# A change to a kernel

A Trainium2 kernel in raw Bass. Each change is traced through the code before it is run; then its result is given, and at the end why.

## The inputs

From the reference program:

~~~python
D_MODEL = 1024
BATCH = 1
SEQ = 256
DEPTH = 2
N_MIXERS = 4
F32 = jnp.float32
ROPE_THETA = 10000.0
DEEPNORM_ALPHA = (2.0 * DEPTH) ** 0.25
DEEPNORM_BETA = (8.0 * DEPTH) ** -0.25
LN_EPS = 1e-5
NEG_INF = -1e30
D_FF = ((8 * D_MODEL + 3 * 256 - 1) // (3 * 256)) * 256
RWKV_HEAD_DIM = 64
RWKV_HEADS = D_MODEL // RWKV_HEAD_DIM
RWKV_LORA_DECAY = 64
RWKV_LORA_ICLR = 64
RWKV_LORA_GATE = 128
RWKV_GN_EPS = 64e-5
GDN_HEAD_DIM = 128
GDN_HEADS = D_MODEL // GDN_HEAD_DIM
GDN_CONV = 4
GDN_CHUNK = 64
GDN_QKV = 3 * GDN_HEADS * GDN_HEAD_DIM
GDN_PROJ = 4 * GDN_HEADS * GDN_HEAD_DIM + 2 * GDN_HEADS
DIFF_HEADS = 8
DIFF_HEAD_DIM = D_MODEL // (2 * DIFF_HEADS)
ATTN_Q_BLOCK = 128
SWA_HEAD_DIM = 64
SWA_Q_HEADS = D_MODEL // SWA_HEAD_DIM
SWA_KV_HEADS = SWA_Q_HEADS // 8
SWA_WINDOW = 128
SWA_QKV = (SWA_Q_HEADS + 2 * SWA_KV_HEADS) * SWA_HEAD_DIM
N_META = 16
BLOCK = 128
SSD_HEADS = 8
SSD_HEAD_DIM = 64
SSD_D = SSD_HEADS * SSD_HEAD_DIM
SSD_GROUPS = 2
SSD_STATE = 64
def setup_inputs(seed=0):
    out = dict(first_inputs(seed))
    for name, value in second_inputs(seed + 1).items():
        if name != "x":
            out[name + "_2"] = value
    return out
def setup_inputs(seed=0):
    import zlib
    import numpy as np
    out = dict(_drawn_inputs(seed))
    spreads = {}
    factors = {'rwkv_w1': 8.0,
     'rwkv_w2': 8.0,
     'rwkv_a0': 5.752,
     'rwkv_k_k': 4.178,
     'rwkv_gn_g': 8.0,
     'rwkv_gn_b': 8.0,
     'gdn_norm_g': 8.0,
     'conv_b_2': 6.205,
     'd_skip_2': 8.0,
     'ssd_norm_g_2': 7.804,
     'fox_f_b_2': 27.984,
     'mla_q_norm_g_2': 8.0,
     'mla_kv_norm_g_2': 8.0}
    for name, (base, spread) in spreads.items():
        noise = np.random.default_rng([zlib.crc32(name.encode()), seed]).standard_normal(out[name].shape)
        drawn = base * np.exp(spread * noise) if base else spread * noise
        out[name] = jnp.asarray(drawn.astype(out[name].dtype))
    for name, factor in factors.items():
        out[name] = (out[name] * factor).astype(out[name].dtype)
    return out
~~~

## The kernel

This version passes the check below. Parts that the changes do not touch are left out, as marked.

~~~python
from contextlib import ExitStack
import numpy as np
import concourse.bass as bass
from concourse import mybir
ALU = mybir.AluOpType
ACT = mybir.ActivationFunctionType
F32 = mybir.dt.float32
F32R = mybir.dt.float32r
AX_X = mybir.AxisListType.X
P = 128
D = 1024
DT = D // P
SEQ = 256
META = 16
TALL = META + SEQ
# ... lines 16 to 20 left out
RING = 5
HIGHS = 3
# ... lines 23 to 26 left out
BANKS = 8
PIECES = [(0, 1), (0, 0)] + [(0, q) for q in range(2, 6)] + [(1, q) for q in range(6)]
FIRST = 2
PIECE_SLABS = 4
ADA_SLABS = len(PIECES) * PIECE_SLABS
# ... lines 32 to 90 left out
def low_by_vector_engine(q):
    n = max(i for i in range(len(STAGES)) if STAGE_AT[i] <= q)
    return STAGES[n] == "ffn" and HIGHS <= q - STAGE_AT[n] < HIGHS + FT
def param_columns():
    cols, at = {}, 0
    def add(name, n):
        nonlocal at
        cols[name] = at
        at += n
# ... lines 100 to 123 left out
    cols["_n"] = at
    return cols
def constants():
    parts, cols, at = [], {}, 0
    def add(name, a):
        nonlocal at
# ... lines 130 to 132 left out
        cols[name] = at
        at += a.shape[1]
# ... lines 135 to 157 left out
    add("half", np.stack([i < 64, i >= 64], 1))
# ... lines 159 to 165 left out
    cols["_n"] = at
    return cols, np.concatenate(parts, 1)
class Counts:
    def __init__(self):
        self.sent, self.taken, self.last = {}, {}, None
    def sig(self, sem):
        self.sent[sem] = self.sent.get(sem, 0) + 1
        self.last = (sem, self.sent[sem])
        return sem
    def nth(self, sem, n=1):
        self.taken[sem] = self.taken.get(sem, 0) + n
        return self.taken[sem]
def first_and_second_block(nc, stream, ada, params, consts, xin, cin, meta, out):
# ... lines 179 to 183 left out
    nv, na, ng = nc.vector, nc.scalar, nc.gpsimd
    with ExitStack() as ctx:
        def sb(name, shape):
            return ctx.enter_context(nc.sbuf_tensor(name, shape, F32))
        def sem(name):
            return ctx.enter_context(nc.semaphore(name))
        ring_at = -(-nc.sbuf_base // 32) * 32
        high_at = ring_at + 4 * RING * BLOCKS * P
        arena_at = high_at + 4 * HIGHS * BLOCKS * P
# ... lines 193 to 196 left out
        ring = over("ring", [P, RING, BLOCKS, P], F32, ring_at)
        ring_low = over("ring_low", [P, RING, BLOCKS, P], F32R, ring_at)
        high = over("high", [P, HIGHS, BLOCKS, P], F32R, high_at)
        ada_ring = over("ada_ring", [P, HIGHS, 2, D], F32, high_at)
# ... lines 201 to 207 left out
        cond = sb("cond", [P, DT])
        one = sb("one", [P, 1])
        acc = sb("acc", [P, 2, D])
# ... lines 211 to 214 left out
        silu_t = sb("silu_t", [P, 2, TALL])
# ... lines 216 to 224 left out
        bank = [ctx.enter_context(nc.psum_tensor(f"bank{b}", [P, 512], F32)) for b in range(BANKS)]
        slab_loaded = [sem(f"slab_loaded{s}") for s in range(RING)]
        slab_used = sem("slab_used")
        inputs_loaded, cond_loaded, consts_loaded = sem("inputs_loaded"), sem("cond_loaded"), sem("consts_loaded")
        ada_loaded = [sem(f"ada_loaded{n}") for n in range(HIGHS)]
        ada_used, first_piece, later_piece = sem("ada_used"), sem("first_piece"), sem("later_piece")
        piece_summed, ada_scaled = sem("piece_summed"), sem("ada_scaled")
        stored = sem("stored")
        high_ready = sem("weights_high_ready")
        low_by_gpsimd, low_by_vector = sem("weights_low_by_gpsimd"), sem("weights_low_by_vector")
        hidden_low = sem("hidden_low")
        input_low, meta_low, a2g = sem("input_low"), sem("meta_low"), sem("meta_high")
        output_ready = sem("output_ready")
        vstep, astep, pool_step = sem("vector_step"), sem("scalar_step"), sem("pool_step")
        full = {r: [sem(f"bank{b}_full_for_{r}") for b in range(BANKS)] for r in ("vector", "scalar")}
        full_for_vector, full_for_scalar = full["vector"], full["scalar"]
        free = {r: [sem(f"bank{b}_free_by_{r}") for b in range(BANKS)] for r in ("vector", "scalar")}
        cond_ready = sem("cond_ready")
        gate_full, silu_ready = sem("gate_full"), sem("silu_ready")
        up_full, hidden_ready = sem("up_full"), sem("hidden_ready")
        resid_ready = sem("resid_ready")
        centered, squared = sem("centered"), sem("squared")
        square_added, base_ready, sums_ready = sem("square_added"), sem("residual_base_ready"), sem("base_sums_ready")
        shift_ready, shift_squared = sem("shift_ready"), sem("shift_squared")
        var_ready, std_ready = sem("var_ready"), sem("std_ready")
        normed, input_high_ready = sem("normed"), sem("input_high_ready")
        lerp_ready, lerp_used = sem("lerp_ready"), sem("lerp_used")
# ... lines 252 to 257 stand in the diff
        def square_sums(T):
            return acc[:, 1, 0:T]
        def slot(i):
            return arena[:, i]
        def tl(i, j, T=SEQ, t0=0):
            return arena[:, i, j, t0:t0 + T]
        def pc(name, j=0, rows=P, width=1):
            return par[0:rows, PC[name] + j:PC[name] + j + width]
        def cm(name, w=P, off=0, rows=P, r0=0):
            return con[r0:rows, CC[name] + off:CC[name] + off + w]
# ... lines 268 to 281 left out
        DS = flat(8, 1536, 2048).rearrange("p (n f) -> p n f", n=4)
        XD = flat(6, 0, 1536).rearrange("p (n f) -> p n f", n=3)
        FV = flat(5, 4 * TALL, 4 * TALL + 768).rearrange("p (n f) -> p n f", n=3)
        MV = flat(3, 4 * TALL, 4 * TALL + 768).rearrange("p (n f) -> p n f", n=3)
        CB = flat(9, 0, 864).rearrange("p (g f) -> p g f", g=2)
        PKT = XX[:, :, :, :].rearrange("p a b f -> p (a b f)")[:, 0:864].rearrange("p (n f) -> p n f", n=2)
        def prob(h):
            return arena[:, 2, 4:7] if h % 2 else prob_even
        def decay_col(i, h, sn):
            return TC[0:sn, i, 12 + h:13 + h]
# ... lines 292 to 297 stand in the diff
        def _(sp):
            slabs = -(-len(M) // BLOCKS)
            def ada_slab(a):
                if a >= HIGHS:
                    sp.wait_ge(ada_used, a - HIGHS + 1)
                sp.dma_start(ada_ring[:, a % HIGHS], ada[a]).then_inc(ada_loaded[a % HIGHS], 16)
            def slab(s):
                if s >= RING:
                    sp.wait_ge(slab_used, s - RING + 1)
                sp.dma_start(ring[:, s % RING], stream[s]).then_inc(slab_loaded[s % RING], 16)
            sp.dma_start(cond[:, :], cin).then_inc(cond_loaded, 16)
            for a in range(HIGHS):
                ada_slab(a)
            for dst, src in ((par[:, :], params), (arena[:, XAS, :, META:TALL], xin), (arena[:, US, :, 0:META], meta)):
                sp.dma_start(dst, src).then_inc(inputs_loaded, 16)
            for a in range(HIGHS, FIRST * PIECE_SLABS):
                ada_slab(a)
            slab(0)
            sp.dma_start(con[:, :], consts).then_inc(consts_loaded, 16)
            for s in range(1, RING):
                slab(s)
            for s in range(RING, PROJ_SLABS + RING):
                slab(s)
                if s - RING < FIRST * PIECE_SLABS:
                    ada_slab(FIRST * PIECE_SLABS + s - RING)
            for a in range(2 * FIRST * PIECE_SLABS, ADA_SLABS):
                ada_slab(a)
            for s in range(PROJ_SLABS + RING, slabs):
                slab(s)
            for half in range(2):
                js = slice(4 * half, 4 * half + 4)
                sp.wait_ge(output_ready, 4 * half + 4)
                sp.dma_start(out[:, js], arena[:, US, js, META:TALL]).then_inc(stored, 16)
            sp.wait_ge(stored, 32)
        @block.tensor
        def _(eng):
            pe = Counts()
            prev = [None] * BANKS
            at, owed, given_back = [0], [], [0]
            def freed(b):
                r = prev[b] or "vector"
                n = pe.nth(free[r][b], 1 if prev[b] else 0)
                prev[b] = None
                return free[r][b], n
            def mm(o, l, r, start=True, stop_=True, hold=False):
                ins = nc.tensor.matmul(o, l, r, start=start, stop=stop_, skip_group_check=True)
                if owed and not hold:
                    ins.then_inc(owed.pop(0), 1)
                return ins
# ... lines 347 to 351 left out
            def closing(b, reader):
                prev[b] = reader
# ... lines 354 to 359 left out
            def w(key):
                while M[at[0]][0] == "pad":
                    at[0] += 1
                n = at[0]
                assert M[n] == key, (M[n], key)
                s = n // BLOCKS
                if n % BLOCKS == 0:
                    eng.wait_ge(slab_loaded[s % RING], 16 * (s // RING + 1))
                    left(s)
                at[0] += 1
                return ring[:, s % RING, n % BLOCKS, :]
            def split_block(key):
                while M[at[0]][0] == "pad":
                    at[0] += 1
                n = at[0]
# ... lines 375 to 384 left out
                at[0] += 1
                return high[:, q % HIGHS, n % BLOCKS, :], ring_low[:, s % RING, n % BLOCKS, :]
# ... lines 387 to 410 left out
            def project_by_parts(stage, name, layer, n_tiles, T, banks, reader, n0=0, freed_by=None):
                for n in range(n_tiles):
# ... lines 413 to 417 left out
                    prev[b] = freed_by or reader
            def project(name, layer, n_tiles, k_tiles, rhs, T, banks, reader, n0=0, ready=None, final=False, freed_by=None):
                for n in range(n_tiles):
                    b = banks[n % len(banks)]
                    eng.wait_ge(*freed(b))
                    for k in range(k_tiles):
                        if n == 0 and ready is not None:
                            eng.wait_ge(ready, pe.nth(ready))
# ... lines 426 to 429 left out
                    prev[b] = freed_by or reader
                if final:
                    prev[b] = None
# ... lines 433 to 470 left out
            def ffn(name_g, name_u, name_d, layer, T, up0):
# ... lines 472 to 500 left out
                left(at[0] // BLOCKS)
# ... lines 502 to 532 left out
                            if l < levels - 1:
                                mm(bank[2 + p][:, o:o + P], XX[:, u, 1], ZZ[:, u], True, True)
                            m = mm(bank[2 + p][:, o + P:o + 2 * P], ZZ[:, u], XX[:, u, 1], True, True, hold=u % 2)
                            if u % 2:
                                m.then_inc(told(2 + p, "vector"), 1)
            def sum_piece(n, b, ready):
                eng.wait_ge(ready, pe.nth(ready))
                eng.wait_ge(*freed(b))
                for f in range(DT):
                    m = mm(bank[b][:, f:f + 1], acc[:, n % 2, P * f:P * f + P], one[:, :], True, True, hold=f == 7)
# ... lines 543 to 550 stand in the diff
            project("rwkv_k", 0, 8, 8, L[0], SEQ, B4, "scalar", ready=lerp_ready)
            owed.append(lerp_used)
            eng.wait_ge(*freed(4))
            eng.wait_ge(*freed(5))
            for k in range(8):
                wk = w(("w1a1", 0, 0, k))
                eng.wait_ge(lerp_ready, pe.nth(lerp_ready))
                m = mm(bank[4][0:64, 0:SEQ], wk[:, 0:64], L[1](k), k == 0, k == 7, hold=k == 7)
                if k == 7:
                    m.then_inc(told(4, "scalar"), 1)
            owed.append(lerp_used)
            eng.wait_ge(lerp_ready, pe.nth(lerp_ready, 8))
            for k in range(8):
                wk = ring[:, ((at[0] - 8 + k) // BLOCKS) % RING, (at[0] - 8 + k) % BLOCKS, :]
# ... lines 565 to 576 left out
            project("rwkv_r", 0, 8, 8, L[1], SEQ, B4, "scalar", ready=lerp_ready)
            owed.append(lerp_used)
            project("rwkv_v", 0, 8, 8, L[0], SEQ, B4, "scalar", ready=lerp_ready)
            owed.append(lerp_used)
            project("g1", 0, 1, 8, L[1], SEQ, [4], "scalar", ready=lerp_ready, final=True)
            eng.wait_ge(a2p, pe.nth(a2p))
            project("g2", 0, 8, 1, lambda k: small[:, 1, 0:SEQ], SEQ, B4, "scalar", final=True)
            left(PROJ_SLABS)
            eng.wait_ge(consts_loaded, 16)
            eng.wait_ge(a2p, pe.nth(a2p))
            row_sums(9, 4, "vector", "hsel", 16)
            eng.wait_ge(v2p, pe.nth(v2p))
            row_sums(3, 5, "scalar", "hsel", 16)
            eng.wait_ge(v2p, pe.nth(v2p))
# ... lines 591 to 597 stand in the diff
                    ts = slice(P * tau, P * tau + P)
                    b = 4 + tau
                    eng.wait_ge(*freed(b))
                    for n, s in enumerate((8, 4, 6, 5)):
                        m = transpose_to(bank[b][:, P * n:P * n + P], arena[:, s, j, ts], hold=n == 3)
                        if n == 3:
                            m.then_inc(told(b, "scalar"), 1)
                for u in range(4):
                    tau, e = u // 2, u % 2
                    ts = slice(P * tau, P * tau + P)
                    b = 6 + e
                    eng.wait_ge(*freed(b))
                    rows = slice(64 * e, 64 * e + 64)
                    ra = arena[rows, 5:8:2, j, ts]
                    mm(bank[b][:, 0:256], arena[rows, 6, j, ts], ra, True, True)
                    mm(bank[b][:, 256:512], arena[rows, 4, j, ts], ra, True, True, hold=True).then_inc(closing(b, "vector"), 1)
                for p in range(2):
                    eng.wait_ge(v2p, pe.nth(v2p))
                    eng.wait_ge(*freed(2 + p))
                    for u in (2 * p, 2 * p + 1):
                        m = transpose_to(bank[2 + p][:, P * (u % 2):P * (u % 2) + P], XX[:, u, 1], hold=u % 2)
# ... lines 619 to 625 stand in the diff
                    b = 4 + tau
                    eng.wait_ge(*freed(b))
                    for e in range(2):
                        m = mm(bank[b][:, 64 * e:64 * e + 64], GM[:, 2 * tau + e, 256:384],
                               TOK[:, tau, 0, 64 * e:64 * e + 64], True, True, hold=e)
                        if e:
                            m.then_inc(told(b, "scalar"), 1)
                for tau in range(2):
                    eng.wait_ge(a2p, pe.nth(a2p))
                    b = 4 + tau
# ... lines 636 to 686 left out
                           tl(7, j)[:, 64 * c:64 * c + 64], True, True, hold=c == 3)
                    if c == 3:
                        m.then_inc(told(b, "vector"), 1)
            eng.wait_ge(v2p, pe.nth(v2p, 4))
            row_sums(5, 4, "scalar", "hsel", 16)
            eng.wait_ge(a2p, pe.nth(a2p))
            spread(small[0:16, 0, 0:SEQ], "hselT", 16, B4, told)
            eng.wait_ge(a2p, pe.nth(a2p))
            row_sums(3, 5, "vector", "hsel", 16)
            eng.wait_ge(v2p, pe.nth(v2p))
# ... lines 697 to 703 stand in the diff
            norm(SEQ)
            first_four("gdn", [("gdn_in", 0, n) for n in range(4)], SEQ, [told(b, "vector") for b in B4])
            prev[0:4] = ["scalar"] * 4
            eng.wait_ge(*freed(4))
            eng.wait_ge(*freed(5))
            w_high, w_low = split_block(("gdn_ba", 0, 0, 0))
            for k in range(8):
                c = slice(16 * k, 16 * k + 8)
                by_parts(bank[4][0:8, 0:SEQ], w_high[:, c], w_low[:, c], input_high("gdn", k, SEQ),
                         input_rest(k, SEQ), k == 0, k == 7, told(4, "scalar"))
# ... lines 714 to 719 left out
            left(-(-at[0] // BLOCKS))
# ... lines 721 to 821 left out
            QT = ((0, 128), (128, 128), (256, 16))
            def by_packed(o, lhs, rhs, hold):
                for i, (s0, sn) in enumerate(QT):
                    m = mm(o[:, s0:T], lhs(i, sn), rhs[0:sn, PK[i]:PK[i] + T - s0], i == 0, i == 2, hold=hold and i == 2)
                return m
            def mixer(l):
                first_four("mixer", [("mix_in", l, n) for n in range(4)], T, [told(b, "vector") for b in B4])
                prev[0:4] = ["scalar"] * 4
# ... lines 830 to 847 left out
                left(-(-at[0] // BLOCKS))
# ... lines 849 to 854 left out
                for i, (s0, sn) in enumerate(QT):
                    for n, row in enumerate((4, 5)):
                        o = 24 * i + 12 * n
                        m = transpose_to(bank[6][0:sn, o:o + 12], arena[0:12, 9, row, s0:s0 + sn], rows=12,
# ... lines 859 to 863 left out
                for i, (s0, sn) in enumerate(QT):
                    b = (2, 3, 6)[i]
                    eng.wait_ge(*freed(b))
                    for j in range(4):
                        m = transpose_to(bank[b][0:sn, P * j:P * j + P], tl(2, j, T)[:, s0:s0 + sn], hold=j == 3)
                        if j == 3:
                            m.then_inc(closing(b, "vector"), 1)
                for i, (s0, sn) in enumerate(QT):
                    b = (7, 0, 1)[i]
                    eng.wait_ge(*freed(b))
                    for n, (s, j) in enumerate(((4, 2), (4, 3), (5, 2), (5, 3))):
                        m = transpose_to(bank[b][0:sn, P * n:P * n + P], tl(s, j, T)[:, s0:s0 + sn], hold=n == 3)
                        if n == 3:
                            m.then_inc(closing(b, "scalar"), 1)
                for g in range(2):
                    for i, (s0, sn) in enumerate(QT):
# ... lines 880 to 882 left out
                        m = mm(bank[b][0:sn, o:o + T - s0], tl(8, 4 + g, T)[:, s0:s0 + sn],
                               tl(2, 5, T)[:, s0:T], True, True, hold=i != 1)
                        if i != 1:
                            m.then_inc(closing(b, "vector"), 1)
                def decays(h):
                    cum = arena[0:12, 9, 5]
                    for i, (s0, sn) in enumerate(QT):
# ... lines 890 to 892 left out
                        mm(bank[b][0:sn, o:o + T - s0], cm("sel12", sn, P * h, 12), cum[:, s0:T], True, False)
# ... lines 894 to 939 left out
                for h in range(8):
# ... lines 941 to 943 left out
                    for i, (q0, qn) in enumerate(QT):
                        for kb in range(i + 1):
                            k0, kn = QT[kb]
                            b, o = ((4, q0), (5, q0 - P), (5, 144))[kb]
                            m = transpose_to(bank[b][0:kn, o:o + qn], prob(h)[0:qn, i, k0:k0 + kn], rows=qn,
# ... lines 949 to 975 left out
        def _(eng):
            a = Counts()
            act = na.activation
            def norm(T, highs=()):
                act(cols[0:1, 61:62], one[0:1, :], ACT.Sqrt).then_inc(a.sig(astep), 1)
                for j in range(7):
# ... lines 982 to 984 left out
                    to = bank[1 + j % 2][:, 0:T] if j else square_sums(T)
                    act(to, tl(9, j, T), ACT.Square).then_inc(a.sig(squared), 1)
# ... lines 987 to 989 left out
                eng.wait_ge(centered, a.nth(centered))
                act(tl(9, 7, T), tl(9, 7, T), ACT.Square).then_inc(a.sig(squared), 1)
                eng.wait_ge(shift_ready, a.nth(shift_ready))
                act(small[:, 0, 0:T], small[:, 0, 0:T], ACT.Square).then_inc(a.sig(shift_squared), 1)
                eng.wait_ge(var_ready, a.nth(var_ready))
                act(small[:, 1, 0:T], small[:, 1, 0:T], ACT.Sqrt).then_inc(a.sig(std_ready), 1)
            def weights_high(q):
                s = HL[q]
                eng.wait_ge(slab_loaded[s % RING], 16 * (s // RING + 1))
# ... lines 999 to 1014 stand in the diff
                    eng.wait_ge(normed, a.nth(normed))
                    if n < len(STAGES):
                        act(input_high(STAGES[n], j, T), tl(9, j, T), ACT.Identity, bias=lnc[:, n, 1, j:j + 1],
                            scale=lnc[:, n, 0, j:j + 1]).then_inc(a.sig(signal), 1)
                        continue
                    act(tl(US, j, T, t0), tl(9, j, T), ACT.Identity, bias=lnc[:, n, 1, j:j + 1],
                             scale=lnc[:, n, 0, j:j + 1]).then_inc(a.sig(signal), 1)
            def ffn(n, T):
                q0 = STAGE_AT[n]
                weights_high(q0 + 2)
                weights_high(q0 + 3)
                for f in range(FT):
# ... lines 1027 to 1029 left out
                    act(silu_t[:, f % 2, 0:T], bank[2 * (f % 3)][:, 0:T], ACT.Silu).then_inc(a.sig(silu_ready), 1)
# ... lines 1031 to 1039 left out
            def copies(n_tiles, banks, dst, func=ACT.Copy, T=SEQ, last=None, **kw):
# ... lines 1041 to 1045 left out
            act(cond[:, :], cond[:, :], ACT.Silu).then_inc(a.sig(cond_ready), 1)
# ... lines 1047 to 1049 left out
            eng.wait_ge(full_for_scalar[4], a.nth(full_for_scalar[4]))
            act(small[0:64, 0, 0:SEQ], bank[4][0:64, 0:SEQ], ACT.Tanh).then_inc(a.sig(a2p), 1)
            eng.wait_ge(full_for_scalar[5], a.nth(full_for_scalar[5]))
            act(small[64:128, 0, 0:SEQ], bank[5][64:128, 0:SEQ], ACT.Copy).then_inc(a.sig(a2p), 1)
            for n in range(8):
                for half, dst in ((0, 5), (1, 6)):
                    b = 2 * (n % 2) + half
                    eng.wait_ge(full_for_scalar[b], a.nth(full_for_scalar[b]))
                    act(tl(dst, n), bank[b][:, 0:SEQ], ACT.Sigmoid, bias=pc("a0" if half else "w0", n)).then_inc(a.sig(free["scalar"][b]), 1)
            for n in range(8):
# ... lines 1060 to 1066 stand in the diff
            copies(8, B4, lambda n: tl(US, n, SEQ, META), last=a2v)
            eng.wait_ge(consts_loaded, 16)
            eng.wait_ge(v2a, a.nth(v2a))
            act(slot(9)[:, :, 0:SEQ], slot(2)[:, :, 0:SEQ], ACT.Square).then_inc(a.sig(a2p), 1)
            eng.wait_ge(v2a, a.nth(v2a))
            act(small[0:16, 2, 0:SEQ], small[0:16, 2, 0:SEQ], ACT.Sqrt).then_inc(a.sig(a2v), 1)
            eng.wait_ge(full_for_scalar[5], a.nth(full_for_scalar[5]))
            act(small[0:16, 1, 0:SEQ], bank[5][0:16, 0:SEQ], ACT.Copy).then_inc(a.sig(free["scalar"][5]), 1)
            eng.wait_ge(v2a, a.nth(v2a))
            act(slot(3)[:, :, 0:SEQ], slot(9)[:, :, 0:SEQ], ACT.Exp, scale=-DECAY_SCALE).then_inc(a.sig(a2v), 1)
            eng.wait_ge(v2a, a.nth(v2a))
# ... lines 1078 to 1091 stand in the diff
                    act(AZ[:, tau, :, 64:128], bank[b][:, 0:P].rearrange("p (n f) -> p n f", n=2), ACT.Copy).then_inc(a.sig(a2p), 1)
                for tau in range(2):
# ... lines 1094 to 1107 stand in the diff
            ffn(0, SEQ)
            norm(SEQ, next_highs(1)), norm_out(1, SEQ)
            weights_high(STAGE_AT[1] + 2)
            rows8 = lambda n, T=SEQ, r=8: arena[0:r, 9, n, 0:T]
            eng.wait_ge(v2a, a.nth(v2a))
            def soft(r, T, alog):
                act(rows8(2, T, r), rows8(1, T, r), ACT.Abs).then_inc(a.sig(astep), 1)
                eng.wait_ge(*a.last)
                act(cols[0:r, 48:49], pc(alog, rows=r), ACT.Exp).then_inc(a.sig(astep), 1)
                act(rows8(2, T, r), rows8(2, T, r), ACT.Exp, scale=-1.0).then_inc(a.sig(a2v), 1)
            for n in range(24):
                b = n % 4
                if n == 3:
                    eng.wait_ge(full_for_scalar[4], a.nth(full_for_scalar[4]))
                    act(rows8(0), bank[4][0:8, 0:SEQ], ACT.Sigmoid).then_inc(a.sig(astep), 1)
                    eng.wait_ge(full_for_scalar[5], a.nth(full_for_scalar[5]))
                    act(rows8(1), bank[5][0:8, 0:SEQ], ACT.Identity, bias=pc("gdn_dtb", rows=8)).then_inc(a.sig(astep), 1)
# ... lines 1125 to 1128 left out
                if n % 2 == 0:
                    weights_high(STAGE_AT[1] + HIGHS + n // 2)
            eng.wait_ge(*a.last)
            act(slot(8)[:, :, 0:SEQ], slot(2)[:, :, 0:SEQ], ACT.Square).then_inc(a.sig(astep), 1)
            act(slot(3)[:, :, 0:SEQ], slot(4)[:, :, 0:SEQ], ACT.Square).then_inc(a.sig(a2p), 1)
            for n in range(24, 32):
# ... lines 1135 to 1137 left out
                if n % 2 == 0 and HIGHS + n // 2 < STAGE_SLABS["gdn"]:
                    weights_high(STAGE_AT[1] + HIGHS + n // 2)
            eng.wait_ge(v2a, a.nth(v2a))
            act(small[0:8, 2, 0:SEQ], small[0:8, 2, 0:SEQ], ACT.Sqrt).then_inc(a.sig(astep), 1)
            act(small[0:8, 1, 0:SEQ], small[0:8, 1, 0:SEQ], ACT.Sqrt).then_inc(a.sig(a2v), 1)
            act(rows8(5, P), rows8(4, P), ACT.Exp, scale=-1.0, bias=rows8(4)[:, P - 1:P]).then_inc(a.sig(a2p), 1)
            for hp in range(4):
# ... lines 1145 to 1147 left out
                for u in range(4):
                    c, h = u % 2, 2 * hp + u // 2
                    act(DC[:, u], bank[6][:, P * u:P * u + P], ACT.Exp, bias=cols[:, 16 + 8 * c + h:17 + 8 * c + h]).then_inc(a.sig(a2p if u == 3 else astep), 1)
                for hh in range(2):
# ... lines 1152 to 1154 left out
                    for n, col in enumerate((h, 8 + h, 32 + h)):
                        act(TOK[:, hh, n], bank[b][:, P * n:P * n + P], ACT.Copy, scale=cols[:, col:col + 1]).then_inc(a.sig(a2p if hh and n == 2 else a2v if not hh and n == 0 else astep), 1)
                both = lambda b: bank[b][:, 0:2 * P].rearrange("p (n f) -> p n f", n=2)
                eng.wait_ge(full_for_scalar[4], a.nth(full_for_scalar[4]))
                act(AZ[:, :, 0], both(4), ACT.Copy).then_inc(a.sig(a2p), 1)
                eng.wait_ge(full_for_scalar[5], a.nth(full_for_scalar[5]))
                act(ZZ[:, 0:4:2], both(5), ACT.Copy).then_inc(a.sig(a2p), 1)
                eng.wait_ge(full_for_scalar[7], a.nth(full_for_scalar[7]))
                act(ZZ[:, 1:4:2], both(7), ACT.Copy).then_inc(a.sig(a2p), 1)
                eng.wait_ge(full_for_scalar[4], a.nth(full_for_scalar[4]))
                act(arena[:, 7, 2 * hp:2 * hp + 2, 0:SEQ], bank[4][:, :].rearrange("p (n f) -> p n f", n=2), ACT.Copy).then_inc(a.sig(free["scalar"][4]), 1)
# ... lines 1166 to 1172 left out
            act(input_parts["ffn"][:, :, 0:META], arena[:, US, :, 0:META], ACT.Copy).then_inc(a.sig(a2g), 1)
            norm(SEQ, next_highs(3)), norm_out(3, SEQ)
            T = TALL
            QT = ((0, 128), (128, 128), (256, 16))
            def mixer(l):
                weights_high(STAGE_AT[4 + 3 * l] + 2)
                eng.wait_ge(v2a, a.nth(v2a))
                for n in range(6):
                    b = n % 4
                    if n == 3:
                        eng.wait_ge(full_for_scalar[4], a.nth(full_for_scalar[4]))
                        act(rows8(1, T, 12), bank[4][0:12, 0:T], ACT.Identity, bias=cols[0:12, 50:51], scale=cm("sign12", 1, 0, 12)).then_inc(a.sig(astep), 1)
# ... lines 1185 to 1188 left out
                    if n % 2 == 0:
                        weights_high(STAGE_AT[4 + 3 * l] + HIGHS + n // 2)
                for n in range(13):
# ... lines 1192 to 1196 left out
                    elif n < 6:
                        for e in range(2):
                            act(tl(7, 2 * (n - 4) + e, T), src, ACT.Copy, scale=cm("half_fox", 1, e)).then_inc(a.sig(free["scalar"][b] if e else astep), 1)
                    elif n < 10:
                        act(tl(4, n - 6, T), src, ACT.Copy).then_inc(a.sig(free["scalar"][b]), 1)
                    else:
                        act(tl(4, n - 6, T), src, ACT.Copy).then_inc(a.sig(free["scalar"][b]), 1)
                    if n % 2 == 0 and HIGHS + (n + 6) // 2 < STAGE_SLABS["mixer"]:
                        weights_high(STAGE_AT[4 + 3 * l] + HIGHS + (n + 6) // 2)
# ... lines 1206 to 1209 left out
                for n in range(2):
                    eng.wait_ge(full_for_scalar[n], a.nth(full_for_scalar[n]))
                    for e in range(2):
                        act(tl(7, 4 + 2 * n + e, T), bank[n][:, 0:T], ACT.Copy, scale=cm("half_mla", 1, e)).then_inc(a.sig(free["scalar"][n] if e else astep), 1)
                for n in range(4):
                    b = (0, 1, 4, 5)[n]
                    eng.wait_ge(full_for_scalar[b], a.nth(full_for_scalar[b]))
                    act(tl(5, n, T), bank[b][:, 0:T], ACT.Copy).then_inc(a.sig(free["scalar"][b] if n < 3 else a2p), 1)
                for i, (s0, sn) in enumerate(QT):
                    b = (7, 0, 1)[i]
                    eng.wait_ge(full_for_scalar[b], a.nth(full_for_scalar[b]))
                    act(FV[0:sn, i], bank[b][0:sn, 0:256], ACT.Copy).then_inc(a.sig(astep), 1)
                    act(MV[0:sn, i], bank[b][0:sn, 256:512], ACT.Copy).then_inc(a.sig(free["scalar"][b]), 1)
                for h in range(8):
                    for i, (s0, sn) in enumerate(QT):
# ... lines 1225 to 1227 left out
                        act(PKT[0:sn, h % 2, PK[i]:PK[i] + T - s0], bank[b][0:sn, o:o + T - s0], ACT.Exp,
                                 bias=cols[0:sn, 24 * i + 12 + h - 0:24 * i + 13 + h] if 0 else decay_col(i, h, sn)).then_inc(a.sig(a2v if i == 2 else astep), 1)
# ... lines 1230 to 1233 left out
                def turned(h):
                    eng.wait_ge(full_for_scalar[5], a.nth(full_for_scalar[5]))
                    for i, (s0, sn) in enumerate(QT):
                        b, o = ((4, 0), (5, 0), (5, 144))[i]
                        act(PKT[0:sn, h % 2, PK[i]:PK[i] + T - s0], bank[b][0:sn, o:o + T - s0], ACT.Copy).then_inc(a.sig(a2p if i == 2 else astep), 1)
                    if h % 2:
                        b = 6 + h // 2 % 2
                        eng.wait_ge(full_for_scalar[b], a.nth(full_for_scalar[b]))
                        act(tl(US, 4 + h // 2, T), bank[b][:, 0:T], ACT.Copy).then_inc(a.sig(free["scalar"][b]), 1)
# ... lines 1243 to 1261 left out
        def _(eng):
# ... lines 1263 to 1265 left out
            def residual(T, coef=None, scale=1.0):
# ... lines 1267 to 1277 left out
                for j in range(DT):
                    b = 6 + j % 2
                    by = coef(j) if coef else scale
# ... lines 1281 to 1300 left out
                    if j >= 4:
                        eng.wait_ge(resid_ready, v.sent[resid_ready])
# ... lines 1303 to 1358 left out
            def weights_low(q):
                eng.wait_ge(high_ready, q + 1)
                nv.tensor_tensor(ring_low[:, HL[q] % RING], ring[:, HL[q] % RING], high[:, q % HIGHS].bitcast(F32),
                                 ALU.subtract).then_inc(low_by_vector, 1)
            def ffn(n, T):
                q0 = STAGE_AT[n]
                weights_low(q0 + HIGHS)
                for f in range(FT):
# ... lines 1367 to 1369 left out
                    nv.tensor_tensor(tl(6 + f // DT, f % DT, T), silu_t[:, f % 2, 0:T], up, ALU.mult).then_inc(v.sig(vstep), 1)
                    nv.tensor_tensor(hidden_high(f, T), silu_t[:, f % 2, 0:T], up, ALU.mult).then_inc(v.sig(hidden_ready), 1)
                    if f < FT - 1:
                        weights_low(q0 + HIGHS + 1 + f)
# ... lines 1374 to 1385 left out
            def modulation(n, b):
                i, q = PIECES[n]
                at = slice(8 * q, 8 * q + 8)
                eng.wait_ge(piece_summed, n + 1)
                nv.tensor_tensor(mods[:, i, at], bank[b][:, 0:DT], pc(f"ada_b{i}", 8 * q, width=DT), ALU.add).then_inc(v.sig(free["vector"][b]), 1)
                eng.wait_ge(*v.last)
                nv.tensor_scalar(mod1[:, i, at], mods[:, i, at], 1.0, None, ALU.add).then_inc(v.sig(vstep), 1)
# ... lines 1393 to 1398 left out
            for n in range(FIRST):
                for k in range(DT):
                    a = PIECE_SLABS * n + k // 2
                    w_k = ada_ring[:, a % HIGHS, k % 2]
                    if k % 2 == 0:
                        eng.wait_ge(ada_loaded[a % HIGHS], 16 * (a // HIGHS + 1))
                    if k == 0:
                        nv.tensor_scalar(acc[:, n], w_k, cond[:, 0:1], None, ALU.mult).then_inc(v.sig(vstep), 1)
                    else:
                        eng.wait_ge(*v.last)
                        nv.scalar_tensor_tensor(out=acc[:, n], in0=w_k, scalar=cond[:, k:k + 1], in1=acc[:, n],
# ... lines 1410 to 1415 stand in the diff
                nv.tensor_scalar(lnc[:, n, 2], g, ALPHA, None, ALU.mult).then_inc(v.sig(vstep), 1)
                nv.tensor_scalar(lnc[:, n, 3], b, ALPHA, None, ALU.mult).then_inc(v.sig(vstep), 1)
                if n > 2:
                    nv.tensor_copy(lnc[:, n, 0], g).then_inc(v.sig(vstep), 1)
                    nv.tensor_copy(lnc[:, n, 1], b).then_inc(v.sig(vstep), 1)
            for n in range(FIRST):
                modulation(n, n)
            eng.wait_ge(*v.last)
            for j in range(DT):
                nv.tensor_scalar(tl(US, j, SEQ, META), tl(XAS, j, SEQ, META), mod1[:, 0, 8 + j:9 + j],
# ... lines 1426 to 1490 left out
            for j in range(DT):
                if j == 0:
                    modulation(FIRST, 0)
# ... lines 1494 to 1508 left out
                modulation(FIRST + 1 + j, 0)
# ... lines 1510 to 1528 left out
            for n, l, q in ((0, 0, 3), (1, 1, 0), (2, 1, 3)):
                g, b = gain_and_bias(n)
                shift, scale = mods[:, l, 8 * q:8 * q + 8], mod1[:, l, 8 * q + 8:8 * q + 16]
                nv.tensor_tensor(lnc[:, n, 0], g, scale, ALU.mult).then_inc(v.sig(vstep), 1)
                nv.tensor_tensor(lnc[:, n, 1], b, scale, ALU.mult).then_inc(v.sig(vstep), 1)
# ... lines 1534 to 1579 left out
            modulation(len(PIECES) - 1, 0)
# ... lines 1581 to 1685 left out
            QT = ((0, 128), (128, 128), (256, 16))
            def mixer(l):
# ... lines 1688 to 1727 left out
                for g in range(2):
                    nv.tensor_scalar(tl(8, 4 + g, T), tl(2, 4, T), cm("half", 1, g), None, ALU.mult).then_inc(v.sig(vstep), 1)
# ... lines 1730 to 1733 left out
                for i, (s0, sn) in enumerate(QT):
# ... lines 1735 to 1737 left out
                for i, (s0, sn) in enumerate(QT):
# ... lines 1739 to 1743 left out
                for g in range(2):
                    for i, (s0, sn) in enumerate(QT):
# ... lines 1746 to 1748 left out
                        nv.tensor_copy(CB[0:sn, g, PK[i]:PK[i] + T - s0], bank[b][0:sn, o:o + T - s0]).then_inc(v.sig(free["vector"][b] if i != 1 else vstep), 1)
                eng.wait_ge(*v.last)
                for h in range(8):
                    eng.wait_ge(a2v, v.nth(a2v))
                    for i, (s0, sn) in enumerate(QT):
                        x = PKT[0:sn, h % 2, PK[i]:PK[i] + T - s0]
                        nv.tensor_tensor(x, x, CB[0:sn, h // 4, PK[i]:PK[i] + T - s0], ALU.mult).then_inc(v.sig(v2p if i == 2 else vstep), 1)
# ... lines 1756 to 1793 left out
            for l in range(DEPTH):
                ffn(3 + 3 * l, T)
                residual(T, scale=0.5)
                norm(4 + 3 * l, T)
                mixer(l)
                residual(T)
                norm(5 + 3 * l, T)
                ffn(5 + 3 * l, T)
                residual(T, scale=0.5)
                norm(6 + 3 * l, T)
# ... lines 1804 to 1810 stand in the diff
                eng.wait_ge(high_ready, q + 1)
                rest(ring_low[:, HL[q] % RING], ring[:, HL[q] % RING], high[:, q % HIGHS].bitcast(F32), low_by_gpsimd)
            def base_sums(T):
                t0 = xview(T)
                eng.wait_ge(base_ready, g.nth(base_ready))
                for half, js in ((0, (1, 2, 3)), (1, (5, 6))):
                    s_ = x_sums(half, T)
                    for j in js:
                        if j > 4 * half + 1:
                            eng.wait_ge(*g.last)
                        first = tl(XAS, 4 * half, T, t0) if j == 4 * half + 1 else s_
                        ng.tensor_tensor(s_, first, tl(XAS, j, T, t0), ALU.add).then_inc(g.sig(sums_ready if j == 6 else pool_step), 1)
            def stage(n, T, Tn):
                q0 = STAGE_AT[n]
                weights_low(q0)
                weights_low(q0 + 1)
                eng.wait_ge(input_low, g.nth(input_low, DT))
                weights_low(q0 + 2)
                base_sums(T)
                if STAGES[n] == "ffn":
                    for f in range(FT):
                        eng.wait_ge(hidden_ready, g.nth(hidden_ready))
                        rest(hidden_rest(f, T), tl(6 + f // DT, f % DT, T), hidden_high(f, T).bitcast(F32), hidden_low)
# ... lines 1834 to 1851 stand in the diff
                if n == 3:
                    eng.wait_ge(a2g, 1)
                    rest(input_parts["low"][:, :, 0:META], arena[:, US, :, 0:META],
                         input_parts["ffn"][:, :, 0:META].bitcast(F32), meta_low)
                stage(n, SEQ if n < 3 else TALL, SEQ if n < 4 else TALL)
def _pack_stream(x):
    def padded(a, rows=P, width=P):
        full = np.zeros((rows, width), np.float32)
        full[: a.shape[0], : a.shape[1]] = a
        return full
# ... lines 1862 to 1894 left out
    for at, (name, layer, n, k) in enumerate(m):
        if name == "pad":
            continue
        out[at // BLOCKS, :, at % BLOCKS] = dense[name, layer][P * k:P * k + P, P * n:P * n + P]
    return out
def _pack_ada(x):
    out = np.empty((ADA_SLABS, P, 2, D), np.float32)
    for n, (i, q) in enumerate(PIECES):
        piece = x["ada_w"][i][:, D * q:D * q + D].reshape(PIECE_SLABS, 2, P, D)
        out[PIECE_SLABS * n:PIECE_SLABS * (n + 1)] = piece.transpose(0, 2, 1, 3)
# ... lines 1905 to 1960 left out
~~~

## The check

Each version is built for the chip and then run in the instruction-level simulator with its race detector on. The run must end, and the outputs must be finite and agree with the reference within bounds. A version can fail by a data race, a semaphore race, a deadlock, NaN or inf, wrong values, a read of memory that it has not written, or a refusal by the build. The simulator fills memory that was never written with NaN and refuses most reads of bytes that still belong to an earlier tile.

## Change 1, to the kernel above

~~~diff
--- before.py
+++ after.py
@@ -252,6 +252,7 @@
         v2p, a2p = sem("vector_result_for_tensor"), sem("scalar_result_for_tensor")
         v2a, a2v = sem("vector_result_for_scalar"), sem("scalar_result_for_vector")
         p2v = sem("tensor_done_for_vector")
+        conds_ready, piece_half = sem("spread_cond_ready"), sem("piece_half_full")
         XAS, US = 0, 1
         def x_sums(half, T):
             return acc[:, 0, TALL * half:TALL * half + T]
@@ -292,6 +293,7 @@
         GM = arena[:, 3].rearrange("p j t -> p (j t)")[:, 0:2048].rearrange("p (u f) -> p u f", u=4)
         def xview(T):
             return TALL - T
+        CONDS = silu_t.rearrange("p a t -> p (a t)")[:, 0:32 * DT].rearrange("p (k m) -> p k m", k=DT)
         norm_of = {"mixer": 0, "ffn": 1}
         block = ctx.enter_context(nc.Block())
         @block.sync
@@ -543,8 +545,27 @@
                     if f == 7:
                         m.then_inc(piece_summed, 1)
                 prev[b] = "vector"
+            def weighted_piece(n, ready):
+                for h in range(2):
+                    eng.wait_ge(*freed(h))
+                for k0 in range(0, DT, 4):
+                    for k in range(k0, k0 + 4, 2):
+                        a = PIECE_SLABS * n + k // 2
+                        eng.wait_ge(ada_loaded[a % HIGHS], 16 * (a // HIGHS + 1))
+                    for h in range(2):
+                        for k in range(k0, k0 + 4):
+                            a, q = PIECE_SLABS * n + k // 2, 32 * (k - k0)
+                            m = mm(bank[h][q:q + 32, 0:512], CONDS[:, k], ada_ring[:, a % HIGHS, k % 2, 512 * h:512 * h + 512],
+                                   k0 == 0, k0 > 0, hold=(h, k - k0) in ((0, 3), (1, 1), (1, 3)))
+                            if h and k - k0 in (1, 3):
+                                m.then_inc(ada_used, 1)
+                            elif k - k0 == 3:
+                                m.then_inc(piece_half, 1)
+                prev[0] = prev[1] = None
+                sum_piece(n, 0, ready)
             for n in range(FIRST):
                 sum_piece(n, n, first_piece)
+            eng.wait_ge(conds_ready, 1)
             U = lambda k: tl(US, k, SEQ, META)
             L = [lambda k: tl(2, k), lambda k: tl(3, k)]
             B4 = [0, 1, 2, 3]
@@ -591,7 +612,7 @@
             spread(small[0:16, 2, 0:SEQ], "hselT", 16, B4)
             for j in range(DT):
                 if j == 0:
-                    sum_piece(FIRST, 0, later_piece)
+                    weighted_piece(FIRST, later_piece)
                 if j == 0:
                     eng.wait_ge(v2p, pe.nth(v2p))
                 for tau in range(2):
@@ -619,7 +640,7 @@
                         if u % 2:
                             m.then_inc(told(2 + p, "vector"), 1)
                 inverse(6)
-                sum_piece(FIRST + 1 + j, 0, later_piece)
+                weighted_piece(FIRST + 1 + j, later_piece)
                 eng.wait_ge(a2p, pe.nth(a2p, 2))
                 eng.wait_ge(v2p, pe.nth(v2p, 2))
                 for tau in range(2):
@@ -697,7 +718,7 @@
             spread(small[0:16, 2, 0:SEQ], "hselT", 16, B4)
             spread(small[0:16, 1, 0:SEQ], "hselT", 16, B4)
             eng.wait_ge(v2p, pe.nth(v2p))
-            sum_piece(len(PIECES) - 1, 0, later_piece)
+            weighted_piece(len(PIECES) - 1, later_piece)
             out_projection("rwkv_out", 0, 8, lambda k: tl(5, k), SEQ)
             norm(SEQ)
             ffn("ffn_in", "ffn_in", "ffn_out", 0, SEQ, FT)
@@ -999,16 +1020,12 @@
                 if q >= HIGHS:
                     eng.wait_ge(slab_used, HL[q - HIGHS] + 1)
                 act(high[:, q % HIGHS], ring[:, s % RING], ACT.Copy).then_inc(a.sig(high_ready), 1)
-            def scaled(a_slab):
-                at = a_slab % HIGHS
-                eng.wait_ge(ada_loaded[at], 16 * (a_slab // HIGHS + 1))
-                for half in range(2):
-                    k = 2 * (a_slab % PIECE_SLABS) + half
-                    piece = a_slab // PIECE_SLABS
-                    to = ada_ring[:, at, half] if k else acc[:, piece % 2]
-                    if k == 0:
-                        eng.wait_ge(piece_summed, piece - 1)
-                    act(to, ada_ring[:, at, half], ACT.Copy, scale=cond[:, k:k + 1]).then_inc(a.sig(ada_scaled), 1)
+            def piece_sums(n):
+                for h in range(2):
+                    eng.wait_ge(piece_half, a.nth(piece_half))
+                    if h:
+                        eng.wait_ge(ada_used, PIECE_SLABS * (n + 1))
+                    act(acc[:, n % 2, 512 * h:512 * h + 512], bank[h][:, :], ACT.Copy).then_inc(a.sig(later_piece if h else astep), 1)
             def norm_out(n, T, signal=input_high_ready):
                 t0 = xview(T)
                 for j in range(DT):
@@ -1060,7 +1077,6 @@
                 b = B4[n % 4]
                 eng.wait_ge(full_for_scalar[b], a.nth(full_for_scalar[b]))
                 act(tl(7, n), bank[b][:, 0:SEQ], ACT.Copy).then_inc(a.sig(free["scalar"][b]), 1)
-                scaled(FIRST * PIECE_SLABS + n)
             copies(8, B4, lambda n: tl(8, n))
             eng.wait_ge(full_for_scalar[4], a.nth(full_for_scalar[4]))
             act(small[:, 1, 0:SEQ], bank[4][:, 0:SEQ], ACT.Sigmoid).then_inc(a.sig(a2p), 1)
@@ -1078,14 +1094,14 @@
             act(slot(5)[:, :, 0:SEQ], slot(5)[:, :, 0:SEQ], ACT.Exp, scale=-DECAY_SCALE).then_inc(a.sig(a2v), 1)
             act(slot(9)[:, :, 0:SEQ], slot(9)[:, :, 0:SEQ], ACT.Exp, scale=DECAY_SCALE).then_inc(a.sig(a2v), 1)
             for j in range(DT):
-                s0 = (2 * FIRST + j) * PIECE_SLABS
+                if j == 0:
+                    piece_sums(FIRST)
                 for tau in range(2):
                     b = 4 + tau
                     eng.wait_ge(full_for_scalar[b], a.nth(full_for_scalar[b]))
                     act(TOK[:, tau], bank[b][:, 0:384].rearrange("p (n f) -> p n f", n=3), ACT.Copy).then_inc(a.sig(astep), 1)
                     act(AZ[:, tau, :, 0:64], bank[b][:, 384:512].rearrange("p (n f) -> p n f", n=2), ACT.Copy).then_inc(a.sig(a2p), 1)
-                scaled(s0)
-                scaled(s0 + 1)
+                piece_sums(FIRST + 1 + j)
                 for tau in range(2):
                     b = 4 + tau
                     eng.wait_ge(full_for_scalar[b], a.nth(full_for_scalar[b]))
@@ -1094,14 +1110,13 @@
                     b = 4 + tau
                     eng.wait_ge(full_for_scalar[b], a.nth(full_for_scalar[b]))
                     act(PP[:, 2 * tau:2 * tau + 2], bank[b][:, 0:256].rearrange("p (n f) -> p n f", n=2), ACT.Copy).then_inc(a.sig(a2p), 1)
-                scaled(s0 + 2)
-                scaled(s0 + 3)
             eng.wait_ge(full_for_scalar[4], a.nth(full_for_scalar[4]))
             act(small[0:16, 0, 0:SEQ], bank[4][0:16, 0:SEQ], ACT.Copy, scale=1.0 / 64).then_inc(a.sig(a2p), 1)
             eng.wait_ge(v2a, a.nth(v2a, 4))
             act(slot(3)[:, :, 0:SEQ], slot(5)[:, :, 0:SEQ], ACT.Square).then_inc(a.sig(a2p), 1)
             eng.wait_ge(v2a, a.nth(v2a))
             act(small[0:16, 2, 0:SEQ], small[0:16, 2, 0:SEQ], ACT.Sqrt).then_inc(a.sig(a2v), 1)
+            piece_sums(len(PIECES) - 1)
             eng.wait_ge(ada_used, ADA_SLABS)
             first_highs(0)
             norm(SEQ), norm_out(0, SEQ)
@@ -1410,6 +1425,9 @@
                                                 op0=ALU.mult, op1=ALU.add).then_inc(v.sig(ada_used if k % 2 else vstep), 1)
                 eng.wait_ge(*v.last)
                 nv.tensor_copy(acc[:, n, 0:1], acc[:, n, 0:1]).then_inc(v.sig(first_piece), 1)
+            nv.memset(silu_t[:, 0], 0.0).then_inc(v.sig(vstep), 1)
+            eng.wait_ge(*v.last)
+            nv.tensor_copy(CONDS[:, :, 0], cond[:, :]).then_inc(v.sig(conds_ready), 1)
             eng.wait_ge(inputs_loaded, 48)
             for n in range(10):
                 g, b = gain_and_bias(n)
@@ -1804,7 +1822,6 @@
         @block.gpsimd
         def _(eng):
             g = Counts()
-            g.sent[ada_used] = FIRST * PIECE_SLABS
             def rest(out, whole, part, signal):
                 ng.tensor_tensor(out, whole, part, ALU.subtract).then_inc(signal, 1)
             def weights_low(q):
@@ -1834,18 +1851,6 @@
                 for q in range(q0 + HIGHS, STAGE_AT[n + 1]):
                     if not low_by_vector_engine(q):
                         weights_low(q)
-            eng.wait_ge(ada_used, FIRST * PIECE_SLABS)
-            for n in range(FIRST, len(PIECES)):
-                for k in range(DT):
-                    a = PIECE_SLABS * n + k // 2
-                    w_k = ada_ring[:, a % HIGHS, k % 2]
-                    eng.wait_ge(ada_scaled, g.nth(ada_scaled))
-                    if k:
-                        if k > 1:
-                            eng.wait_ge(*g.last)
-                        ng.tensor_tensor(acc[:, n % 2], acc[:, n % 2], w_k, ALU.add).then_inc(g.sig(ada_used if k % 2 else pool_step), 1)
-                eng.wait_ge(*g.last)
-                ng.tensor_copy(acc[:, n % 2, 0:1], acc[:, n % 2, 0:1]).then_inc(later_piece, 1)
             eng.wait_ge(piece_summed, len(PIECES) - 1)
             base_sums(SEQ)
             for n in range(len(STAGES)):
~~~

### Trace

1. The hunks in order.
 - Semaphores `conds_ready` and `piece_half` are added.
 - `CONDS` is a view of `silu_t` columns 0 to 255, shaped [128, 8, 32].
 - Tensor engine: `weighted_piece` is added. It reads `ada_ring` and `CONDS`, writes banks 0 and 1, and raises `ada_used` and `piece_half`. A wait on `conds_ready` follows the first two `sum_piece` calls.
 - Three call sites change from `sum_piece` to `weighted_piece`: before the j loop, inside it, and before `out_projection`.
 - Scalar engine: `scaled` goes. `piece_sums` copies banks 0 and 1 into `acc[:, n % 2]` and raises `astep` and `later_piece`. The `scaled` calls in the `tl(7, n)` loop and the j loop go, and `piece_sums` calls appear in the j loop and before `first_highs(0)`.
 - Vector engine: a memset of `silu_t[:, 0]` and a copy into `CONDS[:, :, 0]`.
 - Pool engine: the summing loop over pieces 2 to 11 goes, with its `ada_used` and `later_piece` increments.

2. `CONDS` coverage. `silu_t` is [P, 2, 272] and the memset clears columns 0 to 271, while the view ends at 255. The copy puts `cond` (8 columns) at columns 0, 32, ..., 224, after `eng.wait_ge(*v.last)`. Does the tensor engine read it early? `eng.wait_ge(conds_ready, 1)` stands before every `weighted_piece`. The copy is [128, 8] to [128, 8], and both operands are written SBUF.

3. Arithmetic and legality of `weighted_piece`. For k=0..3 the outputs are partitions 0, 32, 64 and 96, each 32 rows by 512 fp32, which is one bank. `start` holds for k0=0 and is false for k0=4. The Trainium skill's PSUM page says that `first_mm` clears bits over the bank and the written quadrants only, so the four quadrant groups do not disturb each other. Quadrant q ends with slices k and k+4 in its first row and zeros in the other 31. `sum_piece` then sums the 128 partitions against `one`, giving the same total as before. All 128 rows of each bank are written, so the scalar copy meets no unwritten byte.

4. `ada_used` inside one piece. For h=1 the increments fall at k-k0 = 1 and 3, in both k0 trips, so four per piece. For n=2 they give 9, 10, 11, 12. Slab 8 (k=0,1) is last read at h=1, k=1, which gives 9, and slab 11 overwrites the slot of slab 8 on `wait_ge(ada_used, 9)`. The slot hand-back inside a piece is right.

5. `piece_half` inside one piece. The branch `elif k - k0 == 3` is taken for h=0 at k=3 and again at k=7, because it has no test on k0. The values for n=2 are 1 after k0=0 and 2 after k0=4. `piece_sums(2)` waits for 1 and copies `bank[0]`. That count is met with the k=4..7 matmuls into bank 0 still to come, and no other wait orders the h=0 copy behind them; `ada_used` is waited for only `if h`. So the copy and those writes are unordered: a data race in the code, if execution reaches it.

6. Does execution reach it? The removed pool block carried the `ada_used` increments for slabs 8 onward. Previously `scaled(FIRST * PIECE_SLABS + n)` ran during the `tl(7, n)` copies, amid the projections, and the pool engine returned those slabs. Now the only sources are the vector engine's first two pieces, four increments each and 8 in all, and `weighted_piece`.

7. The load queue is unchanged. It issues slabs 0 to 4, then runs `for s in range(RING, PROJ_SLABS + RING)`, with an `ada_slab(8 + s - 5)` after each of the first eight.
 - s=5: slab 5, then ada slab 8, which waits for `ada_used` >= 6.
 - s=6: slab 6, then ada slab 9, which waits for 7.
 - s=7: slab 7, then ada slab 10, which waits for 8. The vector engine supplies all of these.
 - s=8: slab 8, then ada slab 11, which waits for 9.
 The ninth increment exists only at h=1, k=1 of `weighted_piece(FIRST)`. Until then the queue holds slab 9 and everything after it, since the wait is in its program order.

8. Can the tensor engine reach `weighted_piece(FIRST)` with slabs 0 to 8 only? It stands after `rwkv_k`, `w1a1`, `rwkv_r`, `rwkv_v`, `g1` and `g2`, then `row_sums` and `spread`. The visible block counts are 64 + 8 + 64 + 64 + 8 + 8 = 216, plus whatever the omitted lines take. `BLOCKS` is not printed, but two places bound it. `ada_ring` needs 4·3·2·1024 bytes per partition in the area of 4·3·BLOCKS·128 before `arena_at`, so BLOCKS is at least 16. The stage code calls `weights_high` once per two output tiles of eight blocks (`if n % 2 == 0`), and once per feed-forward tile for its gate and up blocks, so a slab is 16 blocks. Nine slabs then hold 144 blocks, against at least 216 needed.

9. Following it through: within the k, r and v projections, block 144 belongs to slab 9, and `w` executes `eng.wait_ge(slab_loaded[9 % RING], 32)`. That load is behind ada slab 11 on the load queue. The load queue waits for the tensor engine's ninth `ada_used`, and the tensor engine waits for slab 9. Could another engine break the cycle? The scalar engine only waits for `ada_used`, the vector engine's eight are spent, and the pool engine no longer raises it. The cycle is closed on every schedule.

10. Remaining places. `later_piece` is raised once per piece at h=1, matching `sum_piece`'s single wait. After `prev[0] = prev[1] = None`, `freed(0)` in `sum_piece` adds no count, and `later_piece` stands after both bank copies on the scalar queue. The use of banks 0 and 1 inside `inverse` lies in omitted lines. The pool engine's wait for `piece_summed` 11 would be met by the tensor engine if it advanced.

11. Weighing. Two faults stand: the early `piece_half` count (a race on bank 0) and the `ada_used` cycle between the load queue and the projections. The race lives inside `weighted_piece(FIRST)`, which the tensor engine does not reach, while the cycle closes during the projections before it, whatever the timing. The expected first failure is a deadlock, with the load queue at ada slab 11 and the tensor engine at slab 9. The residual doubt is the unprinted `BLOCKS`, and a checker that would report the race without running that far.

Verdict before the run: it deadlocks (chance of passing: 2 in 100).

### Result

The version deadlocked.

~~~text
DeadlockException: Deadlock detected!
simulate(): machine quiescent with 61 timeline(s) still parked — deadlock:
  core 0 I-101: parked on SemWait { wait: SyncWait { sync_type: semaphore, id: 112, ant_name: Some("ada_used"), wait_mode: sem_ge_imm, wait_value: Some(9), wait_reg: None }, receive_overhead_ns: 0 }
  core 0 I-17002: parked on SemWait { wait: SyncWait { sync_type: semaphore, id: 137, ant_name: Some("bank0_full_for_scalar"), wait_mode: sem_ge_imm, wait_value: Some(9), wait_reg: None }, receive_overhead_ns: 8 }
  core 0 I-19461: parked on SemWait { wait: SyncWait { sync_type: semaphore, id: 179, ant_name: Some("lerp_used"), wait_mode: sem_ge_imm, wait_value: Some(4), wait_reg: None }, receive_overhead_ns: 7 }
[cut]
~~~

## Trying a fix

Steps 7 to 9 found the deadlock: I-101, parked on `ada_used` >= 9, is the load of ada slab 11, with weight slab 9 behind it. `bank0_full_for_scalar` >= 9 is likely the first `rwkv_v` tile; the rest is cut. Loads from slab 11 must follow the projection slabs. Step 5's race needs one `piece_half` per piece.

~~~diff
--- before.py
+++ after.py
@@ -321,7 +321,7 @@
             for s in range(RING, PROJ_SLABS + RING):
                 slab(s)
-                if s - RING < FIRST * PIECE_SLABS:
+                if s - RING < HIGHS:
                     ada_slab(FIRST * PIECE_SLABS + s - RING)
-            for a in range(2 * FIRST * PIECE_SLABS, ADA_SLABS):
+            for a in range(FIRST * PIECE_SLABS + HIGHS, ADA_SLABS):
                 ada_slab(a)
             for s in range(PROJ_SLABS + RING, slabs):
@@ -560,5 +560,5 @@
                             if h and k - k0 in (1, 3):
                                 m.then_inc(ada_used, 1)
-                            elif k - k0 == 3:
+                            elif k == DT - 1:
                                 m.then_inc(piece_half, 1)
                 prev[0] = prev[1] = None
@@ -1023,7 +1023,8 @@
             def piece_sums(n):
                 for h in range(2):
-                    eng.wait_ge(piece_half, a.nth(piece_half))
                     if h:
                         eng.wait_ge(ada_used, PIECE_SLABS * (n + 1))
+                    else:
+                        eng.wait_ge(piece_half, a.nth(piece_half))
                     act(acc[:, n % 2, 512 * h:512 * h + 512], bank[h][:, :], ACT.Copy).then_inc(a.sig(later_piece if h else astep), 1)
             def norm_out(n, T, signal=input_high_ready):
~~~

Ada slabs 8 to 10 need only the vector engine's eight increments. Slab 11 now follows the last projection load, whose `slab_used` count comes before it is needed. One `piece_half` at k=7 matches one wait, and `ada_used` closes bank 1. The remaining risk is in left-out lines: other uses of banks 0 and 1 or of `silu_t` in the j loop, and the owed `slab_used` increments. The printed orders agree, so a pass is likely. Chance of passing: 83 in 100.

The patched version passed the check.

The run confirms that the load queue now gets past ada slab 11 and that the outputs agree; it was not run on a chip. The patch cures both faults and gives up only the place of ada slabs 11 to 15 among the projection loads. No run tested the `piece_half` hunks alone. "Step 5's race needs one `piece_half` per piece" is too strong: waiting for two counts before the bank 0 copy would also do. The `rwkv_v` reading rests on left-out lines.

## Why change 1 failed

The rule comes from the code: a wait on an in-order queue needs an increment that does not depend on later entries of that queue. Before the change the load order was the same, but `scaled`, called in the `tl(7, n)` loop, and the Pool sums returned those slabs during the projections. A chip would hang too, by the same waits (not run). The second rule: a copy that needs the finished sum in a bank must wait for the last matmul that adds to it, and a copy of a bank must be ordered against every matmul that writes what it reads.

The trace in hindsight. Steps 6 to 9 decided it, and they hold. Step 1 is wrong in one small place: the first changed call stands inside the j loop, under `if j == 0`, not before the loop; nothing in the verdict rests on it. Step 8 rested on the unprinted `BLOCKS`, inferred as 16. A stop at the first v tile fits nine slabs of 16 blocks, 144, if the left-out second-layer decay lines take 8 blocks (64 + 8 + 8 + 64); this is likely, not shown. The early `piece_half` of step 5 was not reached in the failing run. The patched version raises it only at `k == DT - 1` and waits for it once per piece, so it does not have that fault.

To carry over. When the work that hands back ring slots moves to a later point of another engine, recount each slot wait on the load queue against the increments available by then, and check that nothing queued behind that wait is needed to reach the next increment.
